# Pool-queue accumulating DMAs: destination moved to a separate DRAM scratch tensor, with the zero source and the placement of the sequence changed

A Trainium2 kernel in raw Bass, reviewed for correctness before it was run.

## The reference

~~~python
import math
import jax
import jax.numpy as jnp
from jax import lax
import numpy as np
D_MODEL = 2048
BATCH = 1
SEQ = 512
DEPTH = 1
DEC_BATCH = 8
DEC_SEQ = 1
PAST_LEN = 256
PAGE_SIZE = 128
HEAD_DIM = 128
N_HEADS = D_MODEL // 256
N_KV = N_HEADS // 4
GQA_R = N_HEADS // N_KV
D_NSA = N_HEADS * HEAD_DIM
D_GM = D_MODEL // 2
SGU_GROUPS = D_GM // 128
SGU_GW = D_GM // SGU_GROUPS
CHUNK = 128
CMP_LEN = 32
CMP_STRIDE = 16
SEL_LEN = 64
N_SEL = 16
WINDOW = 512
N_BUCKETS = 32
MAX_DIST = 128
D_FF = 4 * D_MODEL
QBLOCK = 128
EPS = 1e-6
NEG = -1e30
FORCE = 1e6
N_IN = 2 * D_GM + D_NSA + 3 * 2 * N_KV * HEAD_DIM + 3 * N_HEADS + 2 * D_MODEL
kernel_name = 'hybrid_gmlp_nsa_decode_step'
def rmsnorm(x, g):
    xf = x.astype(jnp.float32)
    y = xf * lax.rsqrt(jnp.mean(xf * xf, axis=-1, keepdims=True) + EPS)
    return y.astype(x.dtype) * g
def t5_bucket(rel):
    n = jnp.maximum(rel, 0)
    max_exact = N_BUCKETS // 2
    nf = jnp.maximum(n, 1).astype(jnp.float32)
    large = max_exact + (jnp.log(nf / max_exact) / math.log(MAX_DIST / max_exact)
                         * (N_BUCKETS - max_exact)).astype(jnp.int32)
    large = jnp.minimum(large, N_BUCKETS - 1)
    return jnp.where(n < max_exact, n, large)
def masked_softmax(s, mask):
    s = jnp.where(mask, s.astype(jnp.float32), NEG)
    p = jax.nn.softmax(s, axis=-1)
    return jnp.where(mask, p, 0.0)
def split_in(z):
    kvw = 2 * N_KV * HEAD_DIM
    sizes = (2 * D_GM, D_NSA, kvw, kvw, kvw, 3 * N_HEADS, D_MODEL, D_MODEL)
    cuts = [int(c) for c in np.cumsum(sizes)[:-1]]
    return jnp.split(z, cuts, axis=-1)
def project(x, g_mix_norm, w_in, g_sgu, g_q):
    B, T = x.shape[:2]
    z = rmsnorm(x, g_mix_norm) @ w_in
    uv, q, kvc, kvs, kvw, g_nsa, g_a, g_b = split_in(z)
    uv = jax.nn.gelu(uv)
    u = uv[..., :D_GM]
    v = rmsnorm(uv[..., D_GM:], g_sgu)
    q = rmsnorm(q.reshape(B, T, N_KV, GQA_R, HEAD_DIM), g_q) * (HEAD_DIM ** -0.5)
    rows = lambda a: a.reshape(B, T, 2, N_KV, HEAD_DIM)
    gates = jax.nn.sigmoid(g_nsa).reshape(B, T, N_KV, GQA_R, 3)
    return u, v, q, rows(kvc), rows(kvs), rows(kvw), gates, g_a, g_b
def spatial_gate(u, v, w_sgu, b_sgu):
    B, NCH, Tc = v.shape[:3]
    mask = jnp.tril(jnp.ones((Tc, Tc), dtype=bool))
    wm = jnp.where(mask, w_sgu[:, :Tc, :Tc], 0.0)
    vg = v.reshape(B, NCH, Tc, SGU_GROUPS, SGU_GW)
    s = jnp.einsum('gts,bnsgc->bntgc', wm, vg) + b_sgu[:, :Tc].T[:, :, None]
    return u * s.reshape(B, NCH, Tc, D_GM)
def compress(k, w, pos):
    B, L = k.shape[:2]
    r = CMP_LEN // CMP_STRIDE
    n = (L - CMP_LEN) // CMP_STRIDE + 1
    seg = k[:, :(n + r - 1) * CMP_STRIDE].reshape(B, n + r - 1, CMP_STRIDE, N_KV, HEAD_DIM)
    w_seg = w.reshape(r, CMP_STRIDE, HEAD_DIM, HEAD_DIM)
    p_seg = pos.reshape(r, CMP_STRIDE, 1, HEAD_DIM)
    out = jnp.einsum('bnsgd,sde->bnge', seg[:, 0:n] + p_seg[0], w_seg[0])
    for m in range(1, r):
        out = out + jnp.einsum('bnsgd,sde->bnge', seg[:, m:m + n] + p_seg[m], w_seg[m])
    return out
def nsa_keys(kvc, kvs, g_k, pos_cmp_k, w_cmp_k, pos_cmp_v, w_cmp_v):
    kc = rmsnorm(compress(kvc[:, :, 0], w_cmp_k, pos_cmp_k), g_k[0])
    vc = compress(kvc[:, :, 1], w_cmp_v, pos_cmp_v)
    c_end = jnp.arange(kc.shape[1]) * CMP_STRIDE + (CMP_LEN - 1)
    B, L = kvs.shape[:2]
    ns = -(-L // SEL_LEN)
    kvs = jnp.pad(kvs, ((0, 0), (0, ns * SEL_LEN - L), (0, 0), (0, 0), (0, 0)))
    to_blocks = lambda a: jnp.transpose(a.reshape(B, ns, SEL_LEN, N_KV, HEAD_DIM), (0, 3, 1, 2, 4))
    ks = to_blocks(rmsnorm(kvs[:, :, 0], g_k[1]))
    vs = to_blocks(kvs[:, :, 1])
    return kc, vc, c_end, ks, vs
def overlap(nc, ns):
    i = jnp.arange(nc)[:, None] * CMP_STRIDE
    j = jnp.arange(ns)[None, :] * SEL_LEN
    return ((i < j + SEL_LEN) & (i + CMP_LEN > j)).astype(jnp.float32)
def nsa_block(q, q_pos, gates, kc, vc, c_end, ks, vs, kw, vw, kw_pos, rel_bias):
    B, Tq = q.shape[:2]
    bt = rel_bias.reshape(N_BUCKETS, N_KV, GQA_R)
    rel_c = q_pos[:, None] - c_end[None, :]
    bias_c = jnp.transpose(bt[t5_bucket(rel_c)], (2, 3, 0, 1))
    s_c = jnp.einsum('btgrd,bcgd->bgrtc', q, kc) + bias_c
    p_c = masked_softmax(s_c, rel_c >= 0)
    o_c = jnp.einsum('bgrtc,bcgd->btgrd', p_c.astype(vc.dtype), vc)
    ns = ks.shape[2]
    n_pick = min(N_SEL, ns)
    imp = jnp.einsum('bgrtc,cj->bgtj', p_c, overlap(kc.shape[1], ns))
    blk = jnp.arange(ns)[None, :]
    cur = (q_pos // SEL_LEN)[:, None]
    forced = (blk == 0) | (blk == cur) | (blk == cur - 1)
    eligible = blk * SEL_LEN <= q_pos[:, None]
    imp = jnp.where(forced, FORCE, jnp.where(eligible, imp, -1.0))
    _, idx = lax.top_k(imp, n_pick)
    bi = jnp.arange(B)[:, None, None, None]
    gi = jnp.arange(N_KV)[None, :, None, None]
    k_sel = ks[bi, gi, idx]
    v_sel = vs[bi, gi, idx]
    k_pos = idx[..., None] * SEL_LEN + jnp.arange(SEL_LEN)
    rel_s = q_pos[None, None, :, None, None] - k_pos
    bias_s = jnp.moveaxis(jnp.transpose(bt, (1, 0, 2))[gi[..., None], t5_bucket(rel_s)], -1, 2)
    s_s = jnp.einsum('btgrd,bgtnsd->bgrtns', q, k_sel) + bias_s
    p_s = masked_softmax(s_s.reshape(B, N_KV, GQA_R, Tq, -1),
                         (rel_s >= 0).reshape(B, N_KV, 1, Tq, -1))
    o_s = jnp.einsum('bgrtk,bgtkd->btgrd', p_s.astype(vs.dtype),
                     v_sel.reshape(B, N_KV, Tq, -1, HEAD_DIM))
    rel_w = q_pos[:, None] - kw_pos[None, :]
    mask_w = (rel_w >= 0) & (rel_w < WINDOW) & (kw_pos[None, :] >= 0)
    bias_w = jnp.transpose(bt[t5_bucket(rel_w)], (2, 3, 0, 1))
    s_w = jnp.einsum('btgrd,bkgd->bgrtk', q, kw) + bias_w
    p_w = masked_softmax(s_w, mask_w)
    o_w = jnp.einsum('bgrtk,bkgd->btgrd', p_w.astype(vw.dtype), vw)
    return gates[..., 0:1] * o_c + gates[..., 1:2] * o_s + gates[..., 2:3] * o_w
def merge_ffn(x, o_a, o_b, g_a, g_b, w_proj_gmlp, w_proj_nsa, w_out, g_mlp_norm, w_up, w_down):
    mix = jax.nn.sigmoid(g_a) * (o_a @ w_proj_gmlp) + jax.nn.sigmoid(g_b) * (o_b @ w_proj_nsa)
    x = x + mix @ w_out
    hm = rmsnorm(x, g_mlp_norm)
    return x + jnp.square(jax.nn.relu(hm @ w_up)) @ w_down
def layer_prompt(x, rel_bias, g_mix_norm, w_in, g_sgu, w_sgu, b_sgu, g_q, g_k, pos_cmp_k, w_cmp_k,
                 pos_cmp_v, w_cmp_v, w_proj_gmlp, w_proj_nsa, w_out, g_mlp_norm, w_up, w_down):
    B, T = x.shape[:2]
    u, v, q, kvc, kvs, kvw, gates, g_a, g_b = project(x, g_mix_norm, w_in, g_sgu, g_q)
    n_ch = T // CHUNK
    o_a = spatial_gate(u.reshape(B, n_ch, CHUNK, D_GM), v.reshape(B, n_ch, CHUNK, D_GM),
                       w_sgu, b_sgu).reshape(B, T, D_GM)
    kc, vc, c_end, ks, vs = nsa_keys(kvc, kvs, g_k, pos_cmp_k, w_cmp_k, pos_cmp_v, w_cmp_v)
    pad = ((0, 0), (WINDOW, 0), (0, 0), (0, 0))
    kw = jnp.pad(rmsnorm(kvw[:, :, 0], g_k[2]), pad)
    vw = jnp.pad(kvw[:, :, 1], pad)
    def query_block(qb):
        t0 = qb * QBLOCK
        cut = lambda a, n: lax.dynamic_slice_in_dim(a, t0, n, axis=1)
        return nsa_block(cut(q, QBLOCK), t0 + jnp.arange(QBLOCK), cut(gates, QBLOCK), kc, vc, c_end,
                         ks, vs, cut(kw, WINDOW + QBLOCK), cut(vw, WINDOW + QBLOCK),
                         t0 - WINDOW + jnp.arange(WINDOW + QBLOCK), rel_bias)
    o_b = lax.map(query_block, jnp.arange(T // QBLOCK))
    o_b = jnp.moveaxis(o_b, 0, 1).reshape(B, T, D_NSA)
    y = merge_ffn(x, o_a, o_b, g_a, g_b, w_proj_gmlp, w_proj_nsa, w_out, g_mlp_norm, w_up, w_down)
    return y, kvc, kvs, kvw[:, T - min(WINDOW, T):], v[:, ((T - 1) // CHUNK) * CHUNK:]
def layer_sample(x, cache_c, cache_s, win_buf, page_table, rel_bias, g_mix_norm, w_in, g_sgu, w_sgu,
                 b_sgu, g_q, g_k, pos_cmp_k, w_cmp_k, pos_cmp_v, w_cmp_v, w_proj_gmlp, w_proj_nsa,
                 w_out, g_mlp_norm, w_up, w_down):
    B, T = x.shape[:2]
    u, v, q, kvc, kvs, kvw, gates, g_a, g_b = project(x, g_mix_norm, w_in, g_sgu, g_q)
    o_a = spatial_gate(u[:, None], v[:, None], w_sgu, b_sgu).reshape(B, T, D_GM)
    gather = lambda cache: cache[page_table].reshape(B, -1, 2, N_KV, HEAD_DIM)
    full_c = jnp.concatenate([gather(cache_c), kvc], axis=1)
    full_s = jnp.concatenate([gather(cache_s), kvs], axis=1)
    kc, vc, c_end, ks, vs = nsa_keys(full_c, full_s, g_k, pos_cmp_k, w_cmp_k, pos_cmp_v, w_cmp_v)
    nb = win_buf.shape[1]
    full_w = jnp.concatenate([win_buf, kvw], axis=1)
    kw = rmsnorm(full_w[:, :, 0], g_k[2])
    vw = full_w[:, :, 1]
    o_b = nsa_block(q, PAST_LEN + jnp.arange(T), gates, kc, vc, c_end, ks, vs, kw, vw,
                    PAST_LEN - nb + jnp.arange(nb + T), rel_bias).reshape(B, T, D_NSA)
    y = merge_ffn(x, o_a, o_b, g_a, g_b, w_proj_gmlp, w_proj_nsa, w_out, g_mlp_norm, w_up, w_down)
    return y, kvc, kvs, full_w[:, nb + T - min(WINDOW, PAST_LEN + T):], v
def setup_inputs(seed: int = 0) -> dict:
    key = jax.random.key(seed)
    ks = jax.random.split(key, 32)
    n_pages = PAST_LEN // PAGE_SIZE
    n_pool = (5 * DEC_BATCH * n_pages) // 4
    win_buf = min(WINDOW, PAST_LEN)
    nrm = lambda k, shape, scale: jax.random.normal(k, shape, jnp.float32) * scale
    gain = lambda k, shape: 1.0 + 0.02 * jax.random.normal(k, shape, jnp.float32)
    page_table = jax.random.permutation(ks[0], n_pool)[:DEC_BATCH * n_pages]
    page_table = page_table.reshape(DEC_BATCH, n_pages).astype(jnp.int32)
    return {
        'x_prompt': nrm(ks[1], (BATCH, SEQ, D_MODEL), 1.0),
        'x_sample': nrm(ks[2], (DEC_BATCH, DEC_SEQ, D_MODEL), 1.0),
        'cache_cmp_kv': nrm(ks[3], (DEPTH, n_pool, PAGE_SIZE, 2, N_KV, HEAD_DIM), 1.0),
        'cache_sel_kv': nrm(ks[4], (DEPTH, n_pool, PAGE_SIZE, 2, N_KV, HEAD_DIM), 1.0),
        'state_win_kv': nrm(ks[5], (DEPTH, DEC_BATCH, win_buf, 2, N_KV, HEAD_DIM), 1.0),
        'page_table': page_table,
        'rel_bias': nrm(ks[6], (N_BUCKETS, N_HEADS), 0.5),
        'g_mix_norm': gain(ks[7], (DEPTH, D_MODEL)),
        'w_in': nrm(ks[8], (DEPTH, D_MODEL, N_IN), D_MODEL ** -0.5),
        'g_sgu': gain(ks[9], (DEPTH, D_GM)),
        'w_sgu': nrm(ks[10], (DEPTH, SGU_GROUPS, CHUNK, CHUNK), 0.5 * CHUNK ** -0.5),
        'b_sgu': 1.0 + nrm(ks[11], (DEPTH, SGU_GROUPS, CHUNK), 0.1),
        'g_q': gain(ks[12], (DEPTH, HEAD_DIM)),
        'g_k': gain(ks[13], (DEPTH, 3, HEAD_DIM)),
        'pos_cmp_k': nrm(ks[14], (DEPTH, CMP_LEN, HEAD_DIM), 0.1),
        'w_cmp_k': nrm(ks[15], (DEPTH, CMP_LEN, HEAD_DIM, HEAD_DIM), (CMP_LEN * HEAD_DIM) ** -0.5),
        'pos_cmp_v': nrm(ks[16], (DEPTH, CMP_LEN, HEAD_DIM), 0.1),
        'w_cmp_v': nrm(ks[17], (DEPTH, CMP_LEN, HEAD_DIM, HEAD_DIM), (CMP_LEN * HEAD_DIM) ** -0.5),
        'w_proj_gmlp': nrm(ks[18], (DEPTH, D_GM, D_MODEL), D_GM ** -0.5),
        'w_proj_nsa': nrm(ks[19], (DEPTH, D_NSA, D_MODEL), D_NSA ** -0.5),
        'w_out': nrm(ks[20], (DEPTH, D_MODEL, D_MODEL), D_MODEL ** -0.5),
        'g_mlp_norm': gain(ks[21], (DEPTH, D_MODEL)),
        'w_up': nrm(ks[22], (DEPTH, D_MODEL, D_FF), D_MODEL ** -0.5),
        'w_down': nrm(ks[23], (DEPTH, D_FF, D_MODEL), D_FF ** -0.5),
    }
def reference(x_prompt, x_sample, cache_cmp_kv, cache_sel_kv, state_win_kv, page_table, rel_bias,
              g_mix_norm, w_in, g_sgu, w_sgu, b_sgu, g_q, g_k, pos_cmp_k, w_cmp_k, pos_cmp_v, w_cmp_v,
              w_proj_gmlp, w_proj_nsa, w_out, g_mlp_norm, w_up, w_down):
    x_p, x_s = x_prompt, x_sample
    outs = [[] for _ in range(8)]
    for l in range(DEPTH):
        lw = (g_mix_norm[l], w_in[l], g_sgu[l], w_sgu[l], b_sgu[l], g_q[l], g_k[l], pos_cmp_k[l],
              w_cmp_k[l], pos_cmp_v[l], w_cmp_v[l], w_proj_gmlp[l], w_proj_nsa[l], w_out[l],
              g_mlp_norm[l], w_up[l], w_down[l])
        x_p, pc, ps, pw, pv = layer_prompt(x_p, rel_bias, *lw)
        x_s, sc, ss, sw, sv = layer_sample(x_s, cache_cmp_kv[l], cache_sel_kv[l], state_win_kv[l],
                                           page_table, rel_bias, *lw)
        for lst, a in zip(outs, (pc, ps, pw, pv, sc, ss, sw, sv)):
            lst.append(a)
    p_cmp, p_sel, p_win, p_v, s_cmp, s_sel, s_win, s_v = [jnp.stack(a) for a in outs]
    return (x_p, x_s, p_cmp, p_sel, p_win, p_v, s_cmp, s_sel, s_win, s_v)
_drawn_inputs = setup_inputs
def setup_inputs(seed=0):
    import zlib
    import numpy as np
    out = dict(_drawn_inputs(seed))
    spreads = {}
    factors = {'g_mix_norm': 2.73,
     'g_sgu': 2.832,
     'g_q': 8.0,
     'g_k': 8.0,
     'pos_cmp_k': 8.0,
     'g_mlp_norm': 3.158}
    for name, (base, spread) in spreads.items():
        noise = np.random.default_rng([zlib.crc32(name.encode()), seed]).standard_normal(out[name].shape)
        drawn = base * np.exp(spread * noise) if base else spread * noise
        out[name] = jnp.asarray(drawn.astype(out[name].dtype))
    for name, factor in factors.items():
        out[name] = (out[name] * factor).astype(out[name].dtype)
    return out
~~~

## The kernel before

This version failed with a data race:

~~~text
RaceCondition: Single-core race (core 0)
READ(b_lo_113) without proper synchronization with prior op WRITE(acc_v_93) which is Pool instruction #255, but this READ is only synchronized with Pool instructions through #236.
Prior Instruction I-11887 :  PL Memset wait:S[pool_step]>=48 out=[dt.float32@acc_v_93_set:[[520, 128], [1, 520]]] mode=Const constant=0  update:S[pool_step]++1
Current Instruction I-5039 :  PE Matmult out=[dt.float32@mm_set+512:[[2048, 128], [1, 260]]] in=[dt.float32r@b_lo_113_set+7020:[[8320, 128], [1, 260]], dt.float32r@w_hi_50_set+1664:[[2048, 128], [1, 128]]] start_tensor_calc=False stop_tensor_calc=False tile_size=(128, 128) tile_position=(0, 0) 
~~~

Parts that the change does not touch are left out, as marked.

~~~python
from contextlib import ExitStack, contextmanager
import numpy as np
import concourse.bass as bass
from concourse import mybir
F32 = mybir.dt.float32
F32R = mybir.dt.float32r
I32 = mybir.dt.int32
ALU = mybir.AluOpType
ACT = mybir.ActivationFunctionType
P = 128
D_MODEL, SEQ, DEC, PAST, PAGE = 2048, 512, 8, 256, 128
HD, NH, NKV, REP = 128, 8, 2, 4
D_GM, GRP, D_FF = 1024, 8, 8192
CMP_LEN, STRIDE = 32, 16
N_POOL = 20
EPS = 1e-6
NEG = -1e30
NB = 32
TOK = SEQ + DEC
HT = TOK // 2
KT = D_MODEL // P
CH = 4
CK = KT // CH
CW = CK * P
MB = D_MODEL // P
NCH = SEQ // P
NPG = PAST // PAGE
U_CMP, U_KV, U_Q, U_VU, U_GATE = 0, 4, 12, 20, 36
U_PROJ = U_GATE + 2 * MB
U_OUT = U_PROJ + MB
U_FF = U_OUT + MB
UNITS = U_FF
G_FF = 4 * P
NG = D_FF // G_FF
KP = KT // 2
BW = KP * P
NP = 7
A_HALF = NP * HT
BLOCKS = 2 * NP + MB // 2
READS = 6 + MB
B11, T4, B21, B22, T1, T3, T2 = range(NP)
TIMES = (B11, B21, T2, T1, T3, B22, T4)
BANKS = ((0, 2, 0, 1, 0, 1, 0), (4, 2, 4, 5, 4, 5, 4))
FRESH = (True, True, False, True, False, False, False)
DOWN_BANKS = (6, 2, 0, 4)
DOWN_SLOT = (1, 2, 0, 3)
HI_RING = (0, 1, 2) * 6 + (1, 0, 1, 2)
HI_LAST = tuple(max([e for e in range(i) if HI_RING[e] == HI_RING[i]]
                    or [e - BLOCKS for e in range(BLOCKS) if HI_RING[e] == HI_RING[i]]) for i in range(BLOCKS))
X_PIECES = ((0, 1), (1, CK), (CK, 2 * CK), (2 * CK, 3 * CK), (3 * CK, KT))
FIRST_W = {0: 0, 1: 2, 3: 1, 4: 3}
L_ALL = SEQ + DEC * PAST
W_ALL = L_ALL // STRIDE
KVT_W = L_ALL + CMP_LEN
W_PROMPT = (SEQ - CMP_LEN) // STRIDE + 1
W_SAMPLE = (PAST - CMP_LEN) // STRIDE + 1
W_USED = W_ALL
CJ = 8
NREL = 640
N_GATE = 3 * NH
X_SEL, X_WIN = 32, 64
X_ROWS = X_WIN + 1
def seen(i):
    return (P * (i + 1) - CMP_LEN) // STRIDE + 1
class Steps:
# ... lines 66 to 73 left out
    def loop(self, first, last, per):
        with self.eng.Fori(first, last) as i:
            before, start = self.local, self.n
            self.n = start + (i - first) * per
# ... lines 78 to 81 left out
def build(nc, t):
    with ExitStack() as ctx:
        def sem(name):
            return ctx.enter_context(nc.semaphore(name))
        def dram(name, shape):
            return nc.dram_tensor(name, shape, F32).ap()
# ... lines 88 to 170 left out
        pt_sel = at("pt_sel", [P, NCH, P], r2 + 8192)
        pt_win = at("pt_win", [P, NCH, P], r2 + 10240)
        pt_cmp = at("pt_cmp", [P, P], r2 + 12288)
        r3 = top[0]
        sq = new("sq", [P, TOK])
        acc_v = new("acc_v", [P, TOK])
        wg_parts = at("wg_parts", [P, KT, 2 * N_GATE], r2 + 8192, F32R)
        wg_raw = at("wg_raw", [P, KT, N_GATE], r2 + 8192 + 3072)
        gz = at("gz", [P, NCH + 1, N_GATE], r2 + 8192 + 4608)
        g_t = at("g_t", [2 * N_GATE, TOK], r2 + 8192 + 5120)
        v_g = at("v_g", [P, TOK], r3)
        vr_g = new("vr_g", [P, NCH, P])
        toep = new("toep", [P, SEQ])
        q_h = new("q_h", [P, SEQ])
        oh = at("oh", [NB + 1, NREL], r2)
        rb = at("rb", [NB + 1, NH], r2 + 4 * NREL)
        rel_row = at("rel_row", [NH, NREL], r2 + 4 * NREL + 64)
        vx_t = new("vx_t", [P, NKV, X_ROWS])
        rel_s = new("rel_s", [NH, PAST + 4])
        table = new("table", [1, DEC * NPG], I32)
        g_in = at("g_in", [P, 2, 2, TOK], zone + 4 * NH * TOK)
        at_t = at("at_t", [P, KP, 2 * A_HALF], f2, F32R)
        x_home = at("x_home", [P, KP - 1, 2 * A_HALF], f2)
        x_back = at("x_back", [P, MB + 1, TOK], f2)
        o1 = f2 + 4 * (KP - 1) * 2 * A_HALF
        b_hi = at("b_hi", [P, KT, TOK], o1, F32R)
        b_lo = at("b_lo", [P, KT, TOK], o1 + 4 * KT * TOK, F32R)
        o2 = o1 + 8 * KT * TOK
        acc_x = at("acc_x", [P, TOK], o2)
        x2_14 = at("x2_14", [P, TOK], o2 + 4 * TOK)
        x2_15 = at("x2_15", [P, TOK], f2 - 8 * TOK - 32)
        x_sq = at("x_sq", [P, TOK], f2 - 4 * TOK - 32)
        ops = at("ops", [P, NP, HT], f1)
        y_acc = at("y_acc", [P, MB, TOK], o1 + 8 * A_HALF)
        o3 = o1 + 8 * A_HALF + 4 * MB * TOK
        ops_15 = at("ops_15", [P, NP, HT], o3)
        fb_hi = at("fb_hi", [P, 4, TOK], o3, F32R)
        fb_lo = at("fb_lo", [P, 4, TOK], o3 + 16 * TOK, F32R)
        c_00 = at("c_00", [P, TOK], o2)
        c_01 = at("c_01", [P, TOK], o2 + 4 * TOK)
        c_10 = at("c_10", [P, TOK], o3 + 32 * TOK)
        c_11 = at("c_11", [P, TOK], f0)
        assert o3 + 36 * TOK <= o2
        w_hi2 = at("w_hi2", [P, 2, CW], f0 + 4 * TOK, F32R)
        w_sum = at("w_sum", [P, BW], f0 + 4 * TOK + 4 * BW)
        o4 = f0 + 4 * TOK + 8 * BW
        assert o4 == f2 - 8 * TOK - 32 and o4 + 12 * HT + 32 <= f2
        p1_c = at("p1_c", [P, HT], o4)
        p5_c = at("p5_c", [P, HT], o4 + 4 * HT + 16)
        u2_c = at("u2_c", [P, HT], o4 + 8 * HT + 32)
        c_out = ((c_00, c_01), (c_10, c_11))
        ca, cb, cm = na, nr, nq
        mm = nc.alloc_psum_tensor("mm", [P, 4, 512], F32)
        aux = nc.alloc_psum_tensor("aux", [P, 4, 512], F32)
        rel_d = dram("rel_d", [NH, NREL])
        toep_d = dram("toep_d", [NH, P, SEQ])
        gate_d = dram("gate_d", [DEC, N_GATE])
        merge_d = dram("merge_d", [2 * MB, P, TOK])
        x2_d = dram("x2_d", [MB, P, TOK])
        r_d = dram("r_d", [P, TOK])
        raw_loaded = [sem(f"raw_loaded{n}") for n in range(4)]
        hi_split = sem("hi_split")
        lo_split = sem("lo_split")
        chunk_done = sem("chunk_done")
        mm_read = sem("mm_read")
        a_ready = sem("a_ready")
        b_ready = sem("b_ready")
        act_hi = sem("act_hi")
        act_src = sem("act_src")
        x_loaded = [sem(f"x_loaded{n}") for n in range(len(X_PIECES))]
        gains_loaded = sem("gains_loaded")
        consts_loaded = sem("consts_loaded")
        consts_set = sem("consts_set")
        cell_set = sem("cell_set")
        x_squared = sem("x_squared")
        x_added = sem("x_added")
        first_read = sem("first_read")
        squared = sem("squared")
        summed = sem("summed")
        norm_base = sem("norm_base")
        norm_guess = sem("norm_guess")
        z_made = mm_read
        z_read = sem("z_read")
        z_stored = [sem(f"z_stored{n}") for n in range(2)]
        z_copied = sem("z_copied")
        pos_loaded = sem("pos_loaded")
        v_turned = sem("v_turned")
        v_row_made = sem("v_row_made")
        rel_made, rel_done = sem("rel_made"), sem("rel_done")
        rel_stored, toep_stored = sem("rel_stored"), sem("toep_stored")
        toep_loaded = sem("toep_loaded")
        table_loaded = sem("table_loaded")
        page_loaded = [sem(f"page_loaded{n}") for n in range(2)]
        page_turned = sem("page_turned")
        page_read = sem("page_read")
        cmp_loaded = [sem(f"cmp_loaded{n}") for n in range(2)]
        cmp_used = sem("cmp_used")
        kc_made, vc_made = sem("kc_made"), sem("vc_made")
        vcp_turned, vcp_made = sem("vcp_turned"), sem("vcp_made")
        wg_loaded, wg_hi_made, wg_split = sem("wg_loaded"), sem("wg_hi_made"), sem("wg_split")
        gates_summed, g_t_made, gates_turned, gz_made, gz_tanh, gates_made = (
            sem("gates_summed"), sem("g_t_made"), sem("gates_turned"), sem("gz_made"), sem("gz_tanh"),
            sem("gates_made"))
        gate_stored, gate_loaded = sem("gate_stored"), sem("gate_loaded")
        keys_loaded, values_loaded = sem("keys_loaded"), sem("values_loaded")
        smp_static = sem("smp_static")
        smp_vturned, smp_vmade = sem("smp_vturned"), sem("smp_vmade")
        smp_base, smp_guess = sem("smp_base"), sem("smp_guess")
        smp_keys = sem("smp_keys")
        smp_kturned, smp_ks, smp_kw = sem("smp_kturned"), sem("smp_ks"), sem("smp_kw")
        smp_scored, smp_max, smp_exp = sem("smp_scored"), sem("smp_max"), sem("smp_exp")
        smp_probs, smp_pturned, smp_pmade = sem("smp_probs"), sem("smp_pturned"), sem("smp_pmade")
        smp_out, smp_read = sem("smp_out"), sem("smp_read")
        v_acc = sem("v_acc")
        gm_loaded, w_masked, v_normed = sem("gm_loaded"), sem("w_masked"), sem("v_normed")
        v_stored, win_stored = sem("v_stored"), sem("win_stored")
        q_copied, v_copied = sem("q_copied"), sem("v_copied")
        scored, s_max, s_exp, probs = sem("scored"), sem("s_max"), sem("s_exp"), sem("probs")
        p_turned, pt_sel_made, pt_made = sem("p_turned"), sem("pt_sel_made"), sem("pt_made")
        pads_set = sem("pads_set")
        acc_sem = sem('acc_sem')
        aux3_made, aux3_read = sem("aux3_made"), sem("aux3_read")
        g_tanh = sem("g_tanh")
# ... lines 294 to 308 left out
        dve_step, act_step, pool_step = sem("dve_step"), sem("act_step"), sem("pool_step")
        def carry(eng):
            if eng is nc.vector:
                eng.memset(small[:, 170:171], 0.0)
# ... lines 313 to 347 left out
        GATE_OF = (1, 2, 0)
        CONSTS = 16 * 3
# ... lines 350 to 354 left out
        def _(sp_):
# ... lines 356 to 362 left out
            for n, made in enumerate((3, 7, 4, 8)):
                sp_.wait_ge(lo_split, made)
                sp_.dma_start(w_raw[:, n, :], t["w"][2 + n // 2, :, (n % 2) * 2 * CW:(n % 2 + 1) * 2 * CW]
                              ).then_inc(raw_loaded[n], 16)
            with sp_.Fori(2, UNITS // 2) as i:
                for n in range(4):
                    sp_.wait_ge(lo_split, 8 * i - 8 + 2 * n + 2)
# ... lines 370 to 376 left out
            def loads(g, ahead):
# ... lines 378 to 382 left out
                for k in range(8 if ahead else 4):
                    n = DOWN_SLOT[k % 4]
                    sp_.wait_ge(ff_lo, o + 2 * NP + k + 1)
                    load(t["w_ff"][16 * g + 4 + (8 + k if k < 4 else 12 + n)], n)
            with sp_.Fori(0, NG - 1) as g:
                loads(g, True)
            loads(NG - 1, False)
# ... lines 390 to 394 left out
        def _(pe):
# ... lines 396 to 613 left out
            smp_pair(0, [lambda: norm_sum(n_norm_q(NH - 1)), turn_windows,
                         lambda: (smp_values(0)(), smp_turn_keys(0)())])
            with pe.Fori(1, DEC) as b:
                smp_pair(b, [smp_values(b), None, smp_turn_keys(b)])
            pe.wait_ge(smp_read, DEC)
            norm_sum(N_NORM_V, acc_v, (v_acc, GRP))
            pe.wait_ge(norm_base, N_NORM_V + 1)
            def scores(g, h, i):
# ... lines 622 to 670 left out
            for g in range(NKV):
                with pe.Fori(REP * g, REP * (g + 1)) as h:
                    for i in range(NCH):
                        u = (U_GATE // 2 + 2 * h + i // 2, i % 2)
                        unit(u, a_hi, a_lo, a_ready, x_need,
                             [None, (None, None, turn_group(h), mix_group(h))[i],
                              turn_probs(g, h, i), attend(g, h, i)], first_hook=scores(g, h, i))
            with pe.Fori(0, MB // 2) as i:
                for p in range(2):
                    unit((U_PROJ // 2 + i, p), a_hi, a_lo, a_ready, lambda c: KT + CK * (c + 1),
                         projections=True)
            late = lambda u: num(u) + MB - 1
            with pe.Fori(0, MB // 2) as i:
                for p in range(2):
                    unit((U_OUT // 2 + i, p), b_hi, b_lo, b_ready, x_need, before=late)
# ... lines 686 to 720 left out
            def up_first():
# ... lines 722 to 727 left out
                product(0, 1, range(KP - 1))
                norm_sum(N_NORM_X2, acc_x, (x2_squared, MB))
                pe.wait_ge(at_ready, KP)
                product(0, 0, [KP - 1])
# ... lines 732 to 763 left out
            down_group(0)
            with pe.Fori(1, NG) as g:
                up_pair(g, 0)
                up_pair(g, 1)
                down_group(g)
        @block.scalar
        def _(act):
# ... lines 771 to 889 left out
            smp_pair(0)
            with act.Fori(1, DEC - 1) as b:
                beside((U_VU // 2 + b, 0), [None, None, lambda: smp_ks_in(b)])
                smp_pair(b)
# ... lines 894 to 932 left out
            head(0, True, lambda: guess(N_NORM_V))
            with act.Fori(1, REP) as h:
                head(h, True)
            with act.Fori(REP, NH - 1) as h:
                head(h, True)
            head(NH - 1, False)
# ... lines 939 to 941 left out
            def split_hi(count, dst, src, func=ACT.Copy):
                act.wait_ge(act_src, count)
                run(dst, src, func).then_inc(act_hi, 1)
            with act.Fori(0, MB // 2) as i:
                for p in range(2):
                    beside((U_PROJ // 2 + i, p))
# ... lines 948 to 965 left out
            for p in range(2):
                beside((U_OUT // 2, p))
            with act.Fori(1, MB // 2 - 1) as i:
                beside((U_OUT // 2 + i, 0), [None, None, lambda: operands_hi(i - 1)])
                beside((U_OUT // 2 + i, 1))
# ... lines 971 to 1016 left out
            ff_group(0, True)
            with act.Fori(1, NG - 1) as g:
                ff_group(g, True)
            ff_group(NG - 1, False)
# ... lines 1021 to 1023 left out
        def _(dve):
# ... lines 1025 to 1037 left out
            def mean(n, count, w=None):
                dve.wait_ge(summed, n + 1)
                dst, src = (halves(na[:, :]), aux[:, 0:2, 0:HT]) if w is None else (na[:, 0:w], aux[:, 0, 0:w])
                dve.tensor_scalar(dst, src, 1.0 / count, EPS, ALU.mult, ALU.add).then_inc(norm_base, 1)
            def newton(n, dst, w=TOK):
                dve.wait_ge(norm_guess, n + 1)
                steps.did(dve.scalar_tensor_tensor(nq[:, 0:w], nq[:, 0:w], -0.5, na[:, 0:w], ALU.mult, ALU.mult))
                steps.did(dve.scalar_tensor_tensor(dst, nq[:, 0:w], 1.5, nr[:, 0:w], ALU.add, ALU.mult))
            def scale_out(u, dst):
                dve.wait_ge(chunk_done, CH * num(u) + CH)
# ... lines 1048 to 1070 left out
            def x_sums(first, end):
                for d in (8, 4, 2, 1)[first:end]:
                    dve.wait_ge(x_squared, KT)
                    last = dve.tensor_tensor(x_two[:, 0:d, :], x_two[:, 0:d, :], x_two[:, d:2 * d, :], ALU.add)
                    if d > 1:
                        steps.did(last)
# ... lines 1077 to 1131 left out
            def compressed(kv, dst, made):
                dve.wait_ge(cmp_used, (kv + 1) * CMP_LEN // CJ)
                src = aux[:, 2 + kv, 0:NKV * (W_ALL + 1)].rearrange("p (g w) -> p g w", g=NKV)
                steps.did(dve.tensor_copy(vs_tmp[:, kv:kv + 1], src[:, 0, W_ALL:W_ALL + 1]))
                dve.tensor_scalar(dst[:, :, :], src[:, :, 0:W_USED], vs_tmp[:, kv:kv + 1], None, ALU.add
                                  ).then_inc(made, 1)
            def gates_in():
# ... lines 1139 to 1141 left out
            def gates_added():
                dve.wait_ge(gates_turned, 1)
                parts = aux[:, 3, 0:2 * N_GATE * (NCH + 1)].rearrange("p (t n) -> p t n", n=2 * N_GATE)
                steps.did(dve.tensor_copy(gz[:, :, :], parts[:, :, 0:N_GATE]))
                dve.tensor_tensor(gz[:, :, :], gz[:, :, :], parts[:, :, N_GATE:2 * N_GATE], ALU.add
                                  ).then_inc(gz_made, 1)
            def gates_out():
                dve.wait_ge(gz_tanh, 1)
                dve.tensor_scalar(gates[:, :, :], gz[:, :, :], 0.5, 0.5, ALU.mult, ALU.add).then_inc(gates_made, 1)
            def key_windows_norm():
                newton(N_NORM_C, nr[:, 0:NKV * W_USED], NKV * W_USED)
# ... lines 1153 to 1186 left out
            def smp_norms(b):
                dve.wait_ge(keys_loaded, 48 * b + 48)
                for n in range(4):
                    for g in range(NKV):
                        k = stage[:, n, g * HD:(g + 1) * HD]
                        last = dve.tensor_tensor_reduce(junk[:, 2 * n + g, :], k, k, 1.0, 0.0, ALU.mult, ALU.add,
                                                        k_ss[:, 2 * n + g:2 * n + g + 1])
                steps.did(last)
                dve.tensor_scalar(k_a, k_ss, 1.0 / HD, EPS, ALU.mult, ALU.add).then_inc(smp_base, 1)
            def smp_scale_keys(b):
                dve.wait_ge(smp_guess, b + 1)
                steps.did(dve.tensor_tensor(k_q, k_r, k_r, ALU.mult))
                steps.did(dve.scalar_tensor_tensor(k_q, k_q, -0.5, k_a, ALU.mult, ALU.mult))
                steps.did(dve.scalar_tensor_tensor(k_rs, k_q, 1.5, k_r, ALU.add, ALU.mult))
                for n in range(4):
                    for g in range(NKV):
# ... lines 1203 to 1220 left out
            def smp_softmax(b):
                dve.wait_ge(smp_scored, b + 1)
                carry(nc.vector)
                r = rel_s[:, 0:PAST + 1]
                rc = rel_s[:, CMP_LEN - 1:CMP_LEN - 1 + STRIDE * (W_SAMPLE - 1) + 1:STRIDE]
                for n, (s_, bias, w) in enumerate(((aux[0:NH, 2, 0:PAST + 1], r, PAST + 1),
                                                   (aux[0:NH, 3, 0:PAST + 1], r, PAST + 1),
                                                   (aux[0:NH, 2, 300:300 + W_SAMPLE], rc, W_SAMPLE))):
                    last = dve.tensor_tensor_reduce(sp[:, n, 0:w], s_, bias, 1.0, -3e38, ALU.add, ALU.max,
                                                    mx[0:NH, n:n + 1])
                steps.did(last)
# ... lines 1232 to 1247 left out
            def smp_result(b):
                dve.wait_ge(smp_out, b + 1)
                carry(nc.vector)
                dve.tensor_copy(q_t[:, :, bass.ds(SEQ + b, 1)].rearrange("p h o -> p (h o)"), aux[:, 1, 0:NH]
                                ).then_inc(smp_read, 1)
# ... lines 1253 to 1265 left out
            smp_pair(0)
            with steps.loop(1, DEC, 7) as b:
                beside((U_VU // 2 + b, 0), [lambda: smp_scale_keys(b), lambda: smp_values_in(b),
                                            lambda: smp_keys_in(b)],
# ... lines 1270 to 1285 left out
            def smp_gating():
                dve.wait_ge(v_normed, 1)
                dve.wait_ge(gm_loaded, 32)
                for g in range(GRP):
                    last = dve.tensor_scalar(na[:, DEC * g:DEC * (g + 1)], v_t[:, g, SEQ:TOK], w00[:, g:g + 1],
                                             b_bc[:, g, 0:1], ALU.mult, ALU.add)
                steps.did(last)
                steps.did(dve.tensor_tensor(u_t[:, :, SEQ:TOK], u_t[:, :, SEQ:TOK],
                                            na[:, 0:DEC * GRP].rearrange("p (g b) -> p g b", g=GRP), ALU.mult))
            def softmax(h, a, i):
# ... lines 1296 to 1302 left out
                for n, (x, s_, bias) in enumerate((
                        (p_s[:, 0:w], aux[:, 0, 0:w], toep[:, o:SEQ]),
                        (p_w[:, 0:w], aux[:, 1, 0:w], toep[:, o:SEQ]),
                        (p_c[:, 0:seen(i)], aux[:, 2, 0:seen(i)], toep[:, oc:oc + STRIDE * (seen(i) - 1) + 1:STRIDE]))):
                    last = dve.tensor_tensor_reduce(x, s_, bias, 1.0, -3e38, ALU.add, ALU.max, mx[:, n:n + 1])
                steps.did(last)
                dve.tensor_scalar(mn, mx, -1.0, -0.1 * NEG, ALU.mult, ALU.min).then_inc(s_max, 1)
# ... lines 1310 to 1317 left out
            def group(h, i):
# ... lines 1319 to 1322 left out
                if i == 3:
                    dve.wait_ge(aux3_made, 6 * h + 5)
                    dve.tensor_tensor(na[:, 0:SEQ].rearrange("p (k t) -> p k t", k=NCH),
                                      aux[:, 3, :].rearrange("p (k t) -> p k t", k=NCH),
                                      b_bc[:, bass.ds(h, 1), :].to_broadcast([P, NCH, P]), ALU.add
                                      ).then_inc(aux3_read, 1)
                    dve.wait_ge(aux3_read, 6 * h + 5)
# ... lines 1330 to 1358 left out
            head(0, [[None, None, v_norm, lambda: v_scaled(1, 2)],
                     [lambda: v_scaled(2, 3), lambda: v_scaled(3, 5), lambda: v_scaled(5, 6), v_norm_end],
                     [None, None, None, smp_gating]])
            with steps.loop(1, REP, 16) as h:
                head(h)
            with steps.loop(REP, NH - 1, 16) as h:
                head(h)
            head(NH - 1, [[None] * CH] * 3 + [[lambda: mixed_chunk(0), None, None, None]])
            dve.wait_ge(aux3_read, 6 * NH)
            for c in range(1, CH):
                mixed_chunk(c)
            with dve.Fori(0, MB // 2) as i:
                for p in range(2):
                    m = 2 * i + p
# ... lines 1373 to 1381 left out
                    dve.wait_ge(mm_read, 2 * n - U_PROJ + 2)
                    dve.tensor_tensor(cm[:, :], ca[:, :], cb[:, :], ALU.add).then_inc(act_src, 1)
                    dve.wait_ge(act_src, m + 1)
                    dve.wait_ge(act_hi, 2 * KT + m + 1)
# ... lines 1386 to 1406 left out
            def x2_sum(i, p):
                u = (U_OUT // 2 + i, p)
                dve.wait_ge(x_in_loaded[p], 16 * i + 16)
                dve.wait_ge(chunk_done, CH * num(u) + CH)
                dve.tensor_tensor(halves(x2_of(i, p)), pair(p), halves(x2_of(i, p)), ALU.add).then_inc(mm_read, 1)
            for p in range(2):
                beside((U_OUT // 2, p))
                x2_sum(0, p)
            with dve.Fori(1, MB // 2 - 1) as i:
                beside((U_OUT // 2 + i, 0), [lambda: operands_in(i - 1), None, None, lambda: operands_lo(i - 1)])
                x2_sum(i, 0)
# ... lines 1418 to 1426 left out
            def w_sums(g, r, n):
# ... lines 1428 to 1436 left out
                if n == 2:
                    dve.tensor_tensor(a21, a21, a22, ALU.add).then_inc(ff_sum, 1)
                if n == 3:
                    dve.wait_ge(ff_sum, 8 * g + 4 * r + 2)
                    dve.tensor_tensor(w_sum[:, :], a12, w_sum[:, :], ALU.subtract).then_inc(ff_sum, 1)
            def c_in(g, r, n):
                dst = (c_out[r][0][:, 0:HT], c_out[r][1][:, HT:TOK], c_out[r][0][:, HT:TOK])[n]
                dve.wait_ge(ff_used, BLOCKS * g + NP * r + (2, 5, 6)[n])
                dve.wait_ge(ff_copied, 8 * g + 4 * r + (1, 3, 2)[n])
                dve.tensor_tensor(dst, bank(BANKS[r][(1, 4, 5)[n]]), (p1_c, p5_c, u2_c)[n][:, :], ALU.add
                                  ).then_inc(ff_read, 1)
            def hidden(g, n):
# ... lines 1449 to 1457 left out
            def y_in(g, u, first=False):
# ... lines 1459 to 1465 left out
                else:
                    dve.tensor_tensor(y, down_banks(u), y, ALU.add).then_inc(ff_read, 1)
            def y_out(u):
                y = y_acc[:, u, :]
# ... lines 1470 to 1473 left out
                if u % 2 == 0:
                    dve.wait_ge(x2_back[u // 2], 16)
                dve.tensor_tensor(y, y, x_back[:, u, :], ALU.add).then_inc(y_done, 1)
            def x2_base():
                dve.wait_ge(summed, N_NORM_X2 + 1)
                dve.tensor_scalar(halves(y_acc[:, 0, :]), aux[:, 0:2, 0:HT], 1.0 / D_MODEL, EPS, ALU.mult, ALU.add
                                  ).then_inc(norm_base, 1)
            def x2_scale():
                base, r, q, r2 = (y_acc[:, n, :] for n in range(4))
                dve.wait_ge(norm_guess, N_NORM_X2 + 1)
                steps.did(dve.scalar_tensor_tensor(q, q, -0.5, base, ALU.mult, ALU.mult))
                steps.did(dve.scalar_tensor_tensor(r, q, 1.5, r, ALU.add, ALU.mult))
                dve.tensor_tensor(r2, r, r, ALU.mult).then_inc(r_made, 1)
            def first_pair():
# ... lines 1488 to 1561 left out
            ff_group(1)
            with dve.Fori(2, NG - 1) as g:
                ff_group(g)
            ff_group(NG - 1, True)
            y_in(NG - 1, MB - 1)
            y_out(MB - 1)
        @block.gpsimd
        def _(pool):
            steps = Steps(pool, pool_step)
# ... lines 1571 to 1603 left out
            pool.wait_ge(z_copied, 1)
            steps.did(pool.memset(acc_v[:, :], 0.0))
            pool.wait_ge(rel_done, 1)
            pool.dma_start(rel_d, rel_row[:, :]).then_inc(rel_stored, 16)
# ... lines 1608 to 1611 left out
            load_w_cmp(1)
            with pool.Fori(1, DEC // 2) as i:
                for p in range(2):
                    pool.wait_ge(page_turned, 2 * (2 * i + p - 2) + 2)
# ... lines 1616 to 1623 left out
                cut = slice(kv * NKV * HD, (kv + 1) * NKV * HD)
                for k in range(NPG):
                    page = pool.value_load(table[0:1, bass.ds(NPG * b + k, 1)], min_val=0, max_val=N_POOL - 1)
                    pool.dma_start(stage[:, k, cut], t["cache_sel"][page][:, cut]).then_inc(loaded, 16)
                pool.dma_start(stage[:, 2:4, cut], t["state"][b].rearrange("(c p) n -> p c n", c=2)[:, :, cut]
                               ).then_inc(loaded, 16)
            for n in range(2, 2 * CMP_LEN // CJ):
                pool.wait_ge(cmp_used, n - 1)
                load_w_cmp(n)
                if n == 2 * CMP_LEN // CJ - 2:
                    pool.wait_ge(gates_made, 1)
                    pool.dma_start(gate_d, gates[P - DEC:P, NCH, :]).then_inc(gate_stored, 16)
                    pool.wait_ge(gate_stored, 16)
                    pool.dma_start(gs_row, gate_d.rearrange("b (h j) -> h b j", h=NH)).then_inc(gate_loaded, 16)
                    load_keys(0)
            def smp_pair(b, ahead):
                pool.wait_ge(smp_out, b)
                load_values(b)
                pool.wait_ge(smp_base, b + 1)
                pool.tensor_tensor(k_r, k_a, minus_half, ALU.pow).then_inc(smp_guess, 1)
                if ahead:
                    pool.wait_ge(smp_kturned, 2 * b + 2)
                    load_keys(b + 1)
                pool.wait_ge(z_read, 2 * b + 1)
                pool.wait_ge(v_acc, b)
                steps.did(pool.tensor_tensor(sq[:, :], v_t[:, b, :], v_t[:, b, :], ALU.mult))
                pool.tensor_tensor(acc_v[:, :], acc_v[:, :], sq[:, :], ALU.add).then_inc(v_acc, 1)
            with steps.loop(0, DEC - 1, 1) as b:
                smp_pair(b, True)
            smp_pair(DEC - 1, False)
            pool.wait_ge(smp_read, DEC)
            pool.memset(pt_cmp[:, :], 0.0).then_inc(pads_set, 1)
            pool.dma_start(wm[:, :, :], t["w_mix"]).then_inc(gm_loaded, 16)
            pool.dma_start(b_bc[:, :, :].rearrange("p g t -> p (g t)"), t["b_mix"].to_broadcast([P, GRP * P])
                           ).then_inc(gm_loaded, 16)
            pool.wait_ge(gm_loaded, 32)
            pool.affine_select(out=wm[:, :, :], in_=wm[:, :, :], compare_op=ALU.is_ge, fill=0.0, base=0,
                               pattern=[[0, GRP], [1, P]], channel_multiplier=-1).then_inc(w_masked, 1)
            pool.wait_ge(v_normed, 1)
            pool.dma_start(t["v_t"], v_t[:, :, SEQ - P:TOK]).then_inc(v_stored, 16)
            pool.dma_start(t["win"], t["state"]).then_inc(win_stored, 16)
            with steps.loop(0, MB, 2) as m:
                for p in range(2):
                    pool.wait_ge(g_tanh, 2 * m + p + 1)
                    carry(nc.gpsimd)
                    steps.did(pool.tensor_scalar(z[:, p, :], z[:, p, :], 0.5, 0.5, ALU.mult, ALU.add))
                    pool.dma_start(merge_d[2 * m + p], z[:, p, :]).then_inc(g_stored[p], 16)
            pool.wait_ge(aux3_read, 6 * NH)
            pool.wait_ge(v_stored, 16)
            pool.wait_ge(win_stored, 16)
            for p in range(2):
                pool.wait_ge(g_stored[p], 16 * MB)
            with pool.Fori(0, MB // 2) as i:
                for p in range(2):
                    pool.wait_ge(mm_read, U_PROJ + 2 * (2 * i + p) - 2)
                    pool.dma_start(g_in[:, p, :, :], merge_d.rearrange("(m t) p n -> m p t n", t=2)[2 * i + p]
                                   ).then_inc(g_loaded[p], 16)
            pool.wait_ge(mm_read, U_OUT + MB)
            pool.wait_ge(b_ready, MB)
            steps.did(pool.memset(acc_x[:, :], 0.0))
            steps.did(pool.memset(acc_v[:, :], 0.0))
            def x_in(i, p):
                pool.dma_start(x2_of(i, p), t["x_t"][2 * i + p]).then_inc(x_in_loaded[p], 16)
            def x2_spill(i, p):
                m = 2 * i + p
                pool.wait_ge(mm_read, U_OUT + MB + m + 1)
                if not (type(i) is int and i == 0):
                    pool.wait_ge(x2_stored[p], 16 * i)
                pool.dma_start(x2_d[m], x2_of(i, p)).then_inc(x2_stored[p], 16)
                if not (type(i) is int and i == MB // 2 - 1):
                    x_in(i + 1, p)
                if not (type(m) is int and m == 0):
                    pool.wait_ge(x2_squared, m)
                carry(nc.gpsimd)
                steps.did(pool.tensor_tensor(x_sq[:, :], x2_of(i, p), x2_of(i, p), ALU.mult))
                pool.tensor_tensor(acc_x[:, :], acc_x[:, :], x_sq[:, :], ALU.add).then_inc(x2_squared, 1)
            for p in range(2):
                x_in(0, p)
            for p in range(2):
                x2_spill(0, p)
            with steps.loop(1, MB // 2 - 2, 2) as i:
                for p in range(2):
                    x2_spill(i, p)
            for i in range(MB // 2 - 2, MB // 2):
                for p in range(2):
                    x2_spill(i, p)
            with pool.Fori(0, 4) as g:
                for m in range(4):
                    pool.wait_ge(acc_sem, 64 * g + 16 * m)
                    carry(nc.gpsimd)
                    pool.dma_start(x2_d[m], acc_v[:, :], accum_op=ALU.add).then_inc(acc_sem, 16)
            pool.wait_ge(acc_sem, 256)
            pool.wait_ge(r_made, 1)
            pool.dma_start(r_d, y_acc[:, 3, :]).then_inc(r_stored, 16)
            pool.wait_ge(r_stored, 16)
            for p in range(2):
                pool.wait_ge(x2_stored[p], 16 * (MB // 2))
            pool.wait_ge(ff_used, BLOCKS * (NG - 1) + 2 * NP)
            pool.dma_start(x_back[:, MB, :], r_d).then_inc(r_back, 16)
            for n in range(MB // 2):
                pool.dma_start(x_back[:, 2 * n:2 * n + 2, :], x2_d[2 * n:2 * n + 2].rearrange("m p n -> p m n")
                               ).then_inc(x2_back[n], 16)
_INS = ["x_t", "w", "w_ff", "gains", "one_hot", "rel_bias", "w_00", "table", "w_cmp", "pos", "cache_cmp", "cache_sel",
        "state", "w_gates", "w_mix", "b_mix"]
_OUTS = [("y_t", (MB, P, TOK)), ("kv_t", (U_Q, P, TOK)), ("v_t", (P, GRP, P + DEC)), ("win", (DEC, PAST, 512))]
def _layout(a):
    w_in = a["w_in"][0]
    x = np.concatenate([a["x_prompt"][0], a["x_sample"][:, 0]], 0)
    kvw = 2 * NKV * HD
    def blocks(w, rows=KT):
        n = w.shape[1] // P
        return w.reshape(rows, P, n, P).transpose(2, 1, 0, 3).reshape(n, P, rows * P)
    o = 2 * D_GM
    uv, q = blocks(w_in[:, :o]), blocks(w_in[:, o:o + NH * HD])
    o += NH * HD
    kv = [blocks(w_in[:, o + n * kvw:o + (n + 1) * kvw]) for n in range(3)]
    o += 3 * kvw
    w_gates = w_in[:, o:o + N_GATE].reshape(KT, P, N_GATE).transpose(1, 0, 2)
    o += N_GATE
    ga, gb = blocks(w_in[:, o:o + D_MODEL]), blocks(w_in[:, o + D_MODEL:])
    pairs = lambda f, s: np.stack([f, s], 1).reshape(-1, P, KT * P)
    up, down = a["w_up"][0], a["w_down"][0]
    parts = [kv[0], kv[1][[0, 2, 1, 3]], kv[2][[0, 2, 1, 3]], q, pairs(uv[GRP:], uv[:GRP]), pairs(ga, gb),
             np.concatenate([blocks(a["w_proj_gmlp"][0], GRP), blocks(a["w_proj_nsa"][0], NH)], 2),
             blocks(a["w_out"][0])]
    w_up = up.reshape(KP, 2, P, D_FF // P // 2, 2, P).transpose(3, 4, 1, 2, 0, 5).reshape(NG, 8, P, BW)
    w_dn = down.reshape(NG, 4, P, MB // 2, 2, P).transpose(0, 3, 2, 4, 1, 5).reshape(NG, MB // 2, P, BW)
    cols = lambda g: g.reshape(-1, P).T
    rel = SEQ - 1 - np.arange(NREL)
    far = np.maximum(rel, 1).astype(np.float32)
    bucket = NB // 2 + (np.log(far / (NB // 2)) / np.log(128 / (NB // 2)) * (NB // 2)).astype(np.int32)
    bucket = np.where(rel < NB // 2, rel, np.minimum(bucket, NB - 1))
    bucket = np.where(rel < 0, NB, bucket)
    one_hot = (np.arange(NB + 1)[:, None] == bucket[None]).astype(np.float32)
    w_sgu = a["w_sgu"][0]
    w_cmp = np.stack([a["w_cmp_k"][0], a["w_cmp_v"][0]]).reshape(2 * CMP_LEN // CJ, CJ, HD, HD)
    return {
        "x_t": x.T.reshape(KT, P, TOK),
        "w": np.concatenate(parts),
        "w_ff": np.concatenate([w_up, w_dn], 1).reshape(-1, P, BW),
        "gains": np.concatenate([cols(a["g_mix_norm"][0]), cols(a["g_mlp_norm"][0]), cols(a["g_sgu"][0]),
                                 cols(a["g_q"][0]), cols(a["g_k"][0])], 1),
        "one_hot": one_hot,
        "rel_bias": a["rel_bias"],
        "w_00": w_sgu[None, :, 0, 0],
        "table": a["page_table"].reshape(1, DEC * NPG),
        "w_cmp": w_cmp.transpose(0, 2, 1, 3),
        "pos": np.stack([a["pos_cmp_k"][0].T, a["pos_cmp_v"][0].T]).reshape(2, HD, 2, STRIDE).transpose(0, 1, 3, 2),
        "cache_cmp": a["cache_cmp_kv"].reshape(N_POOL, PAGE, kvw),
        "cache_sel": a["cache_sel_kv"].reshape(N_POOL, PAGE, kvw),
        "state": a["state_win_kv"].reshape(DEC, PAST, kvw),
        "w_gates": w_gates,
# ... lines 1776 to 1778 left out
def kernel(**inputs):
    import concourse.bacc as bacc
    from concourse.bass_utils import run_bass_kernel_spmd
    nc = bacc.Bacc("TRN2", target_bir_lowering=False, num_devices=1, dynamic_dma_scratch_size=8192)
    arrays = {n: np.ascontiguousarray(x) for n, x in _layout({k: np.asarray(v) for k, v in inputs.items()}).items()}
    t = {n: nc.dram_tensor(f"in_{n}", arrays[n].shape, mybir.dt.from_np(arrays[n].dtype), kind="ExternalInput").ap()
         for n in _INS}
    t |= {n: nc.dram_tensor(f"out_{n}", shape, F32, kind="ExternalOutput").ap() for n, shape in _OUTS}
# ... lines 1787 to 1800 left out
~~~

## The change

The Pool engine exercises accumulating DMAs into DRAM without touching data that the layer uses. A new scratch tensor `y_d` receives four stores of zeros from `acc_x`, then four rounds of four `accum_op=ALU.add` DMAs of the same zeros, serialised through `acc_sem`. The second memset of `acc_v`, whose bytes now belong to `b_lo`, is dropped. The sequence moves ahead of the x2 spill, where `acc_x` is still zero.

~~~diff
--- before.py
+++ after.py
@@ -227,8 +227,9 @@
         gate_d = dram("gate_d", [DEC, N_GATE])
         merge_d = dram("merge_d", [2 * MB, P, TOK])
         x2_d = dram("x2_d", [MB, P, TOK])
         r_d = dram("r_d", [P, TOK])
+        y_d = dram("y_d", [4, P, TOK])
         raw_loaded = [sem(f"raw_loaded{n}") for n in range(4)]
         hi_split = sem("hi_split")
         lo_split = sem("lo_split")
         chunk_done = sem("chunk_done")
@@ -1680,9 +1681,16 @@
                                    ).then_inc(g_loaded[p], 16)
             pool.wait_ge(mm_read, U_OUT + MB)
             pool.wait_ge(b_ready, MB)
             steps.did(pool.memset(acc_x[:, :], 0.0))
-            steps.did(pool.memset(acc_v[:, :], 0.0))
+            for m in range(4):
+                pool.dma_start(y_d[m], acc_x[:, :]).then_inc(acc_sem, 16)
+            with pool.Fori(0, 4) as g:
+                for m in range(4):
+                    pool.wait_ge(acc_sem, 64 * g + 64 + 16 * m)
+                    carry(nc.gpsimd)
+                    pool.dma_start(y_d[m], acc_x[:, :], accum_op=ALU.add).then_inc(acc_sem, 16)
+            pool.wait_ge(acc_sem, 320)
             def x_in(i, p):
                 pool.dma_start(x2_of(i, p), t["x_t"][2 * i + p]).then_inc(x_in_loaded[p], 16)
             def x2_spill(i, p):
                 m = 2 * i + p
@@ -1706,14 +1714,8 @@
                     x2_spill(i, p)
             for i in range(MB // 2 - 2, MB // 2):
                 for p in range(2):
                     x2_spill(i, p)
-            with pool.Fori(0, 4) as g:
-                for m in range(4):
-                    pool.wait_ge(acc_sem, 64 * g + 16 * m)
-                    carry(nc.gpsimd)
-                    pool.dma_start(x2_d[m], acc_v[:, :], accum_op=ALU.add).then_inc(acc_sem, 16)
-            pool.wait_ge(acc_sem, 256)
             pool.wait_ge(r_made, 1)
             pool.dma_start(r_d, y_acc[:, 3, :]).then_inc(r_stored, 16)
             pool.wait_ge(r_stored, 16)
             for p in range(2):
~~~

## The check

The check is the build for the chip, then a run in the instruction-level simulator with its race detector on. The run must end, and the outputs must be finite and agree with the reference within bounds. The ways it can end:

A. it passes
B. a data race: two accesses to the same memory (SBUF, PSUM or DRAM) that nothing orders, a PSUM bank conflict among them
C. a semaphore race: a wait that different increments can meet, or an increment or clear that is not ordered with a wait and can change what the wait sees
D. deadlock or hang: instructions wait on each other for ever, whether the build finds the cycle, the simulator stops, or the run times out
E. NaN or inf turns up in an output or on the way
F. wrong values: finite, but they differ from the reference by more than the check allows
G. a read of memory that was never written or still holds another tile's data, or an access out of bounds
H. the build refuses the kernel: no space, an operand or instruction that the hardware rules do not allow, or a check of the builder such as low-precision accumulation
I. the chip stops the program with an error

## The review, before the run

**The reported race.** The Pool memset of `acc_v` hit `b_lo`, which PE reads in the `U_OUT` units. The new code no longer writes `acc_v` at this point. The only memset left is `acc_x`, at `o2 = o1 + 8 * KT * TOK`.
- `b_hi` and `b_lo` take 4·16·520 = 33,280 bytes per partition each, so `b_lo` ends exactly at `o2`.
- `x2_14` starts at `o2 + 4 * TOK`, directly after `acc_x`.
- The memset itself is unchanged and still follows `pool.wait_ge(mm_read, U_OUT + MB)` and `pool.wait_ge(b_ready, MB)`.

**Memset to first DMA.** `steps.did(pool.memset(acc_x[:, :], 0.0))` increments `pool_step`, and the next Pool instruction waits for it. The tool message shows this form as `wait:S[pool_step]>=48`. The first store to `y_d[0]` therefore reads finished zeros. One `did` fewer is harmless, because `Steps` counts in `self.n` and the later `steps.loop` starts from there.

**`acc_sem` counts.** Four plain stores give 4·16 = 64. The wait is `64 * g + 64 + 16 * m`.
- At g=0, m=0 it is 64, which needs all four stores.
- At g=0, m=3 it is 112, and the DMA brings the count to 128, the first wait of g=1.
- At g=3, m=3 it is 304, and the last DMA makes 320, which `pool.wait_ge(acc_sem, 320)` requires.

Every wait equals the total issued so far, so no partial completion can satisfy it early. `acc_sem` has no other visible user once the old loop is deleted.

**`y_d`.** Each `y_d[m]` is written once before it is accumulated into, so no NaN from unwritten DRAM is read. Two accumulates into one `y_d[m]` are four DMAs apart, with a full completion wait between them. The Trainium skill's DMA page asks for that wait and allows accumulation only from GpSimd, which is the issuer here. Both sides are [128, 520] fp32. Nothing reads `y_d`.

**`acc_x` reused after the DMA reads.** Its next writer is `pool.tensor_tensor(acc_x[:, :], acc_x[:, :], x_sq[:, :], ALU.add)` in `x2_spill`. This is on Pool and after the wait for 320. PE's `norm_sum(N_NORM_X2, acc_x, (x2_squared, MB))` follows through `x2_squared`. The later alias `c_00`, also at `o2`, comes after that norm sum. Zeros are still in `acc_x` when the sum of squares starts.

**Progress.** The inserted block waits only on its own DMAs. Pool delays `x_in(0, p)`, so DVE waits longer on `x_in_loaded` and PE waits behind `mm_read`. None of them has to advance before Pool continues. Twenty transfers of about 266 KB cost time and close no cycle.

**Old loop removed.** `x2_d` is no longer altered between spill and reload. `x2_stored` still orders the reload into `x_back`. Numerics are untouched.

**Build.** `accum_op` from Pool inside `pool.Fori`, with a wait value that depends on the loop variable, was in the version that built and began to simulate. `y_d` adds DRAM only, and the four unsynchronised stores are fewer than the eight larger `x_back` loads.

**Least trusted place.** `carry(nc.gpsimd)` inside the new loop has a partly hidden body. If its Pool branch is a memset of one column of `small`, like the vector branch, sixteen such writes run with no `steps.did` between them. In the other visible Pool uses, a `did` follows each carry. Here the intervening wait is on the DMA, whose completion does not prove that the memset finished. A detector strict about same-engine write-after-write would object. The writes are in order on one engine, store the same constant and touch the same partitions, so each Q7 core overwrites only its own bytes. No read follows them in the visible code, so an objection is the less likely outcome. The other doubt is that the earlier run stopped before its accumulating DMAs, so no result here shows the simulator executing them.

Chances: A 70%, B 14%, C 3%, D 3%, E 1%, F 3%, G 2%, H 3%, I 1%.

Forecast: A

## The result

The version failed with a data race.

~~~text
RaceCondition: Single-core race (core 0)
WRITE(small_54) without proper synchronization with prior op WRITE(small_54) which is Pool instruction #259, but this WRITE is only synchronized with Pool instructions through #254.
Prior Instruction I-11901 :  PL TensorTensor wait:S[acc_sem]>=R[Pool_tmp_11898] out=[dt.float32@small_54_set+171:[[192, 128], [1, 1]]] in=[dt.float32@ones_52_set:[[128, 128], [1, 1]], dt.float32@ones_52_set:[[128, 128], [1, 1]]] op=AluOpType.mult 
Current Instruction I-11906 :  PL TensorTensor wait:S[acc_sem]>=R[Pool_tmp_11903] out=[dt.float32@small_54_set+171:[[192, 128], [1, 1]]] in=[dt.float32@ones_52_set:[[128, 128], [1, 1]], dt.float32@ones_52_set:[[128, 128], [1, 1]]] op=AluOpType.mult 
~~~

## The repair

A later version passed the same check. Against the failing version:

~~~diff
--- before.py
+++ after.py
@@ -283,19 +283,19 @@
         smp_probs, smp_pturned, smp_pmade = sem("smp_probs"), sem("smp_pturned"), sem("smp_pmade")
         smp_out, smp_read = sem("smp_out"), sem("smp_read")
         v_acc = sem("v_acc")
         gm_loaded, w_masked, v_normed = sem("gm_loaded"), sem("w_masked"), sem("v_normed")
         v_stored, win_stored = sem("v_stored"), sem("win_stored")
         q_copied, v_copied = sem("q_copied"), sem("v_copied")
         scored, s_max, s_exp, probs = sem("scored"), sem("s_max"), sem("s_exp"), sem("probs")
         p_turned, pt_sel_made, pt_made = sem("p_turned"), sem("pt_sel_made"), sem("pt_made")
         pads_set = sem("pads_set")
-        acc_sem = sem('acc_sem')
+        acc_sem = [sem(f'acc_sem{m}') for m in range(4)]
         aux3_made, aux3_read = sem("aux3_made"), sem("aux3_read")
         g_tanh = sem("g_tanh")
         g_stored = [sem(f"g_stored{n}") for n in range(2)]
         g_loaded = [sem(f"g_loaded{n}") for n in range(2)]
         x_in_loaded = [sem(f"x_in_loaded{n}") for n in range(2)]
         x2_squared = sem("x2_squared")
         at_src, at_hi, at_ready = sem("at_src"), sem("at_hi"), sem("at_ready")
         x2_stored = [sem(f"x2_stored{n}") for n in range(2)]
         x2_back = [sem(f"x2_back{n}") for n in range(MB // 2)]
@@ -1677,25 +1677,26 @@
             with pool.Fori(0, MB // 2) as i:
                 for p in range(2):
                     pool.wait_ge(mm_read, U_PROJ + 2 * (2 * i + p) - 2)
                     pool.dma_start(g_in[:, p, :, :], merge_d.rearrange("(m t) p n -> m p t n", t=2)[2 * i + p]
                                    ).then_inc(g_loaded[p], 16)
             pool.wait_ge(mm_read, U_OUT + MB)
             pool.wait_ge(b_ready, MB)
             steps.did(pool.memset(acc_x[:, :], 0.0))
             for m in range(4):
-                pool.dma_start(y_d[m], acc_x[:, :]).then_inc(acc_sem, 16)
-            with pool.Fori(0, 4) as g:
+                pool.dma_start(y_d[m], acc_x[:, :]).then_inc(acc_sem[m], 16)
+            with steps.loop(0, 4, 4) as g:
                 for m in range(4):
-                    pool.wait_ge(acc_sem, 64 * g + 64 + 16 * m)
-                    carry(nc.gpsimd)
-                    pool.dma_start(y_d[m], acc_x[:, :], accum_op=ALU.add).then_inc(acc_sem, 16)
-            pool.wait_ge(acc_sem, 320)
+                    pool.wait_ge(acc_sem[m], 16 * g + 16)
+                    steps.did(pool.tensor_tensor(small[:, 171:172], ones[:, 0:1], ones[:, 0:1], ALU.mult))
+                    pool.dma_start(y_d[m], acc_x[:, :], accum_op=ALU.add).then_inc(acc_sem[m], 16)
+            for m in range(4):
+                pool.wait_ge(acc_sem[m], 80)
             def x_in(i, p):
                 pool.dma_start(x2_of(i, p), t["x_t"][2 * i + p]).then_inc(x_in_loaded[p], 16)
             def x2_spill(i, p):
                 m = 2 * i + p
                 pool.wait_ge(mm_read, U_OUT + MB + m + 1)
                 if not (type(i) is int and i == 0):
                     pool.wait_ge(x2_stored[p], 16 * i)
                 pool.dma_start(x2_d[m], x2_of(i, p)).then_inc(x2_stored[p], 16)
                 if not (type(i) is int and i == MB // 2 - 1):
~~~

## Why

**The fault.** The new loop on Pool calls `carry(nc.gpsimd)` sixteen times, four per trip over four trips. No instruction between two calls shows that the earlier one has finished. The tool text gives the body of the Pool branch: a `TensorTensor` of `ones` by `ones` into one column, `small_54_set+171`. All sixteen calls write that same column.

Neither printed instruction carries an `update:` field. The `acc_v` memset in the earlier message does: `update:S[pool_step]++1`. So a carry signals nothing when it completes.

The wait on the second carry is `wait:S[acc_sem]>=R[Pool_tmp_11903]`. In the visible code only the DMAs raise `acc_sem`. The DMA after a carry, `pool.dma_start(y_d[m], acc_x[:, :], accum_op=ALU.add).then_inc(acc_sem, 16)`, does not wait for that carry. Its completion therefore says nothing about the carry.

**The numbers.** In the earlier run the `acc_v` memset was Pool instruction #255. The `acc_x` memset stands directly before it, and the change adds no Pool instruction ahead of either. That makes the `acc_x` memset #254.

If each DMA counts as one instruction and the loop's register work as none, the four stores to `y_d` are #255 to #258. The first carry, g=0 and m=0, is then #259, the prior operation in the message.

The stores come after `steps.did(pool.memset(acc_x[:, :], 0.0))`, so their completion proves the memset, #254. The DMA behind carry #259 adds no later proof. The carry for m=1 is thus "only synchronized with Pool instructions through #254". The count rests on that numbering rule, which the tool does not state, but both figures fit it.

**Why other carries pass.** In `x2_spill` and the `g_tanh` loop a carry is followed by a `steps.did(...)` instruction. The wait on `pool_step` that follows evidently covers the carry as well. The accumulating loop has no such instruction. It had none before the change either; the earlier run stopped on another race.

**The repair.** Two lines address the reported fault.
- `steps.did(pool.tensor_tensor(small[:, 171:172], ones[:, 0:1], ones[:, 0:1], ALU.mult))` makes the same write with a `pool_step` increment. What follows on Pool then waits for it.
- `with steps.loop(0, 4, 4) as g:` replaces `pool.Fori(0, 4)`, because the loop now makes four steps per trip and the step count has to advance with `g`.

This is a real ordering, so it cures the fault and does not merely silence the check.

Splitting `acc_sem` into four does not address this message. With one semaphore each wait already equalled the total issued so far: 64 before the first accumulate, 320 at the end. With four, the store and four accumulates give 16 + 4·16 = 80 on each, which the final waits require. The split lets the four destinations proceed independently. It also changes which DMA a wait proves, but by itself proves no carry.

**Not settled.** No run shows the single-semaphore form with only the `steps` lines changed, so whether the split was also needed to pass is open. The bodies of `carry` and `Steps` are partly left out; their behaviour is read from the tool text and from their uses.

## On a chip

Probably only the checker objects: every carry writes the same product of the same `ones` to the same column and partitions, and no visible line reads that column. The Trainium skill's GPSIMD page says consecutive Pool instructions are no barrier between Q7 cores, but the hazard it measures is reading partitions that a different core wrote, and here each core rewrites only its own. No chip run is shown, and a read in the left-out lines is not excluded.

## The review in hindsight

The review named the right place and mechanism: "sixteen such writes run with no `steps.did` between them", with a DMA wait "whose completion does not prove that the memset finished". It supposed that the write was a memset, where the tool shows a tensor multiply; that does not alter the argument. It still chose A and gave B 14%.

The wrong step was to go from "The writes are in order on one engine, store the same constant and touch the same partitions" to "an objection is the less likely outcome". That argues that the overlap is harmless, but the question was whether the detector accepts it. The review allowed that a strict detector would object, but judged without evidence that program order on one engine would more likely satisfy the detector, or that equal values would excuse the overlap.

The visible code pointed the other way. Dependent instructions on one engine are paced through `steps.did` or another semaphore that is waited on, as in `steps.did(pool.tensor_tensor(sq[:, :], v_t[:, b, :], v_t[:, b, :], ALU.mult))` before the add that reads `sq`. The review itself observed that every other visible Pool carry is followed by a `did`. The earlier tool message, though for two different engines, also counted order by what the synchronisation had proved ("through #236").

The review closed its `acc_sem` arithmetic correctly, but that proves only the order of the DMAs. That the loop had been in a version that "built and began to simulate" supports only that it builds, which is how the review used it; the review also noted that the earlier run stopped before these DMAs.

## What to carry to other kernels

When a helper instruction writes a scratch cell, trace what proves each write finished before the next one, even on the same engine and with the same value. A DMA's completion proves an earlier compute instruction only if the DMA was made to wait for it, directly or through another wait or an explicit drain. When a loop is moved or re-enabled, compare it with the other uses of the helper: where a counted step is missing, find what else orders the write or add the step, and a run that stopped earlier on another error does not clear it.
